# A change to a kernel

A Trainium2 kernel in raw Bass. Each change is traced through the code before it is run; then its result is given, and at the end why.

## The inputs

From the reference program:

~~~python
D_MODEL = 1024
BATCH = 1
SEQ = 256
DEPTH = 4
DEC_BATCH = 8
DEC_SEQ = 4
PAST_LEN = 2048
PAGE_SIZE = 128
N_MIXERS = 3
LAYER_MIXER = tuple(i % N_MIXERS for i in range(DEPTH))
N_GDN = LAYER_MIXER.count(0)
N_MLA = LAYER_MIXER.count(1)
N_MLSTM = LAYER_MIXER.count(2)
GDN_HEADS = D_MODEL // 128
GDN_DK = 128
GDN_DV = 128
GDN_CONV = 4
GDN_CHUNK = 64
GDN_QKV = GDN_HEADS * (2 * GDN_DK + GDN_DV)
GDN_Z = GDN_HEADS * GDN_DV
MLA_HEADS = D_MODEL // 128
MLA_NOPE = 128
MLA_ROPE = 64
MLA_V = 128
MLA_Q_RANK = 3 * D_MODEL // 8
MLA_KV_RANK = D_MODEL // 4
MLA_SCALE = (MLA_NOPE + MLA_ROPE) ** -0.5
ROPE_THETA = 10000.0
Q_BLOCK = 128
ML_HEADS = 4
ML_DK = D_MODEL // (2 * ML_HEADS)
ML_DV = D_MODEL // ML_HEADS
ML_CHUNK = 64
ML_QK = ML_HEADS * ML_DK
ML_V = ML_HEADS * ML_DV
D_FF = ((8 * D_MODEL // 3 + 127) // 128) * 128
EPS = 1e-6
kernel_name = 'hybrid_gdn_mla_mlstm_macaron_step'
~~~

The reference program's inputs, by name, type and shape:

~~~text
x_prompt: float32 [1, 256, 1024]
x_sample: float32 [8, 4, 1024]
state_gdn_S: float32 [2, 8, 8, 128, 128]
state_gdn_conv: float32 [2, 8, 3, 3072]
cache_mla_latent: float32 [1, 160, 128, 256]
cache_mla_rope: float32 [1, 160, 128, 64]
state_mlstm_C: float32 [1, 8, 4, 128, 256]
state_mlstm_n: float32 [1, 8, 4, 128]
state_mlstm_m: float32 [1, 8, 4]
page_table: int32 [8, 16]
norm_gains: float32 [4, 6, 1024]
w_ffn_up: float32 [4, 2, 1024, 5632]
w_ffn_down: float32 [4, 2, 2816, 1024]
gdn_w_in: float32 [2, 1024, 4112]
gdn_conv_w: float32 [2, 4, 3072]
gdn_a_log: float32 [2, 8]
gdn_dt_bias: float32 [2, 8]
gdn_norm_w: float32 [2, 128]
gdn_w_out: float32 [2, 1024, 1024]
mla_w_in: float32 [1, 1024, 704]
mla_q_norm: float32 [1, 384]
mla_kv_norm: float32 [1, 256]
mla_w_uq: float32 [1, 384, 1536]
mla_w_ukv: float32 [1, 256, 2048]
mla_w_out: float32 [1, 1024, 1024]
mlstm_w_in: float32 [1, 1024, 3080]
mlstm_i_bias: float32 [1, 4]
mlstm_f_bias: float32 [1, 4]
mlstm_w_out: float32 [1, 1024, 1024]
~~~

## The kernel

This version passes the check below. Parts that the changes do not touch are left out, as marked.

~~~python
from contextlib import ExitStack
import numpy as np
import concourse.bass as bass
from concourse import mybir
F32 = mybir.dt.float32
F32R = mybir.dt.float32r
I32 = mybir.dt.int32
ALU = mybir.AluOpType
ACT = mybir.ActivationFunctionType
AX = mybir.AxisListType
P = 128
D = 1024
KC = D // P
SEQ = 256
# ... lines 15 to 23 left out
CH = 64
# ... lines 25 to 33 left out
LV = 6
# ... lines 35 to 38 left out
def tables():
    def pack(items):
        cols, at, n = [], {}, 0
        for name, a in items:
# ... lines 43 to 46 left out
            cols.append(full)
        return np.concatenate(cols, axis=1), at
# ... lines 49 to 51 left out
    start_g = start_s | ((tok < SEQ) & (tok % CH == 0))
    start_m = start_s | (tok == 0)
    rows = lambda a: np.tile(a.astype(np.float32), (8, 1))
    ck, ci = np.arange(P)[:, None] % CH, np.arange(CH)[None, :]
# ... lines 56 to 59 left out
    gdn = [("mask", np.concatenate([add(ck <= ci), add(ck < ci)], axis=1)),
# ... lines 61 to 63 left out
           ("id2", (ck == ci).astype(np.float32)), ("sid", (st_k == st_i).astype(np.float32))]
    for l in range(1, LV):
# ... lines 66 to 75 left out
           ("eye", np.eye(LH, dtype=np.float32)), ("seq", np.tile(seqcol, (4, 1)))]
    half = ROPE // 2
    inv = (10000.0 ** (-np.arange(half, dtype=np.float32) / half)).astype(np.float32)
    pos = np.where(tok < SEQ, tok, PAST + (tok - SEQ) % NT).astype(np.float32)
    ang = (inv[:, None] * pos[None, :]).astype(np.float32)
    causal = np.where(i <= j, 0.0, NEG).astype(np.float32)
    own = np.full((NS, NB, NS), NEG, np.float32)
    for b in range(NB):
        for r in range(NS):
            own[r, b, b * NT:b * NT + r % NT + 1] = 0.0
    mla = [("cos", np.concatenate([np.cos(ang)] * 2)), ("sin", np.concatenate([-np.sin(ang), np.sin(ang)])),
           ("own", own.reshape(NS, NB * NS)), ("causal", np.concatenate([causal, 0 * causal, causal], axis=1)),
           ("fold", np.tile(np.eye(NS, dtype=np.float32), (4, 1))),
           ("norm", np.tile(np.array([[EPS * QR / D, EPS * KVR / D, EPS * EPS]], np.float32), (P, 1)))]
    base = [("ident", np.eye(P, dtype=np.float32)), ("turn", np.eye(P, CH, dtype=np.float32)), ("ones", np.ones((P, P), np.float32))]
    return {"c_base": pack(base), "c_gdn": pack(gdn), "c_mla": pack(mla), "c_mlstm": pack(mls)}
SIGNALS = {
# ... lines 93 to 103 stand in the diff
    "mla": dict(
        a_tab_in=32, a_pages_in=16, a_tok_out=96, a_lat_in0=512, a_lat_in1=512, a_lat_in2=512, a_lat_in3=512, a_wk_turned=4, a_css=2,
        a_k_done=4, a_v_done=4, a_ql_done=1, a_tok_turned=1, a_sc_done=8, a_p_turned=8,
        a_pv_done=8, a_own_done=1, a_lat_turned=80, a_ssc_done=8, a_sp_turned=8, a_spv_done=8, a_st_turned=1, a_c_turned=1,
        a_po_done=1, a_ol_done=1, a_ol_turned=1, a_so_done=1, a_so_turned=1, a_craw=3,
        a_csq=3, a_act_seq=2, a_croot=2, a_cq_hi=3, a_q_evac=4, a_v=4, a_ql=1, a_p=8, a_pt=8, a_o_hi=8,
        a_ev_a=40, a_ev_d=40, a_sp=8, a_spt=8, a_own_p=1, a_ce=1, a_wkt=4, a_cqn=3, a_ckv=1, a_cq_split=3, a_dve_seq=36,
        a_kr=1, a_q_cos=4, a_q=4, a_k=4, a_qz=1, a_qr2=1, a_olt=1, a_olf=2, a_s_hi=1,
        a_tok=1, a_pm=8, a_max=8, a_pn=8, a_o_low=8, a_o_split=1, a_own_m=1, a_own_s=1, a_smax=8,
        a_sol=8, a_cd=1, a_c=1, a_cb=2, a_po=1, a_so=1,
    ),
    "mlstm": dict(
        l_tab_in=80, l_c_in0=16, l_c_in1=16, l_c_in2=16, l_c_in3=16, l_c_out0=48, l_c_out1=64, l_rows_out=64,
        l_n_turned=2, l_col=1, l_sk=1, l_d=4, l_kk=4, l_ns=1, l_num=2, l_kt=2, l_cp=4, l_u=32, l_ot=5, l_zt=4,
        l_kq=4, l_v=4, l_o=6, l_o_normed=3, l_o_last=2, l_act_seq=1, l_lnp=1, l_lwi=1, l_colx=1, l_ws=1, l_w=4, l_hs=1, l_hn=8, l_cpe=4, l_sg=4,
        l_o_hi=6, l_n_out=1, l_c0_saved=16,
# ... lines 120 to 171 left out
def trunk(nc, a, subs):
# ... lines 173 to 187 left out
    def sem(name):
        name = place[here[0]][name][0] if name in place.get(here[0], {}) else name
        if name not in sems:
            sems[name] = ctx.enter_context(nc.semaphore(name))
        return sems[name]
    def before(name):
        return place[here[0]][name][1] if name in place.get(here[0], {}) else 0
    def once(eng, name, v):
        eng.wait_ge(sem(name), v + before(name))
    with ctx:
# ... lines 198 to 205 left out
        base = sb("base", [P, 2 * P + CH])
        ident, swapped, ones = base[:, 0:P], base[:, CH:CH + P], base[:, P + CH:2 * P + CH]
# ... lines 208 to 214 left out
        psum = ctx.enter_context(nc.psum_tensor("psum", [P, 8, 512], F32))
# ... lines 216 to 277 left out
        def act_split_half(act, u, part):
            half = slice(H * part, H * part + H)
# ... lines 280 to 291 left out
        def pe_unit(pe, u, outs, hi, lo, start, stop, i=0, ready=None, late=0, leave=None):
# ... lines 293 to 295 left out
            for m, out in enumerate(outs):
                if late and m == 1:
                    pe.wait_ge(ln_done, late)
                c = slice(m * P, min((m + 1) * P, n))
# ... lines 300 to 348 left out
        def pe_filled(pe, u, bank, count, cols=T):
            pe.wait_ge(hi_ready, u + 1)
            buf = w_hi[slot(u)]
            for _ in range(count):
                pe.matmul(psum[:, bank, 0:cols], buf[:, 0:P], buf[:, 256:256 + cols], start=True, stop=True)
# ... lines 354 to 387 left out
        first_half, last_half = slice(0, H), slice(H, KC)
# ... lines 389 to 508 left out
        def dve_update(dve, n):
            dve.wait_ge(r_ready, 2 * n + 2)
            t = sem("x_term")
            def chunk(i):
                w_ = KC // cuts(n + 1)
                c = slice(w_ * i, w_ * i + w_)
# ... lines 515 to 604 left out
        def dve_ffn(dve, n):
            u0, f0 = ubase[n], nffn[n] * PAIRS
            def pair(j, i, first=False, second=False):
# ... lines 608 to 623 left out
                sl = slice(2 * j, 2 * j + 2) if isinstance(i, int) else bass.ds(4 * i + 2 * j, 2)
# ... lines 625 to 641 left out
        SP, PE, ACTE, DVE, POOL = {"ffn": sp_ffn}, {"ffn": pe_ffn}, {"ffn": act_ffn}, {"ffn": dve_ffn}, {}
        token_tiles = [(slice(0, P), a["x_prompt"][0, 0:P, :], a["y_prompt"][0, 0:P, :]),
                       (slice(P, 2 * P), a["x_prompt"][0, P:2 * P, :], a["y_prompt"][0, P:2 * P, :]),
                       (slice(SEQ, T), a["x_sample"].rearrange("b t d -> (b t) d"),
# ... lines 646 to 653 left out
        if any(q[0] == "gdn" for q in subs):
# ... lines 655 to 664 left out
            ident_r, mask_r = carve_r("g_identr", [P, P]), carve_r("g_maskr", [P, 2 * CH])
# ... lines 666 to 675 left out
            M2 = [carve(f"g_m2{g}", [P, 4, 2, 2, CH]) for g in range(2)]
            B = [carve(f"g_b{g}", [P, 8, CH]) for g in range(2)]
            X = [carve(f"g_x{g}", [P, 8, CH]) for g in range(2)]
            XT = [carve(f"g_xt{g}", [P, 8, CH]) for g in range(2)]
# ... lines 680 to 693 left out
            R = [flat_f[:, 512 * g:512 * g + 512].rearrange("p (q i) -> p q i", q=8) for g in range(2)]
# ... lines 695 to 706 left out
            WT = nc.alloc_sbuf_tensor_at("g_wt", [P, 2, 2, 8, CH], F32, offset=free_at + 4 * karea)
            U = nc.alloc_sbuf_tensor_at("g_u", [P, 2, 2, 4, P], F32, offset=free_at + 4 * varea)
            KQM = [[nc.alloc_sbuf_tensor_at(f"g_kqm{g}{q}", [P, 4, NB, 2, NS], F32,
                                            offset=split_at + 4 * UNIT * (NSPL * (1 - g) + q)) for q in range(NSPL)] for g in range(2)]
            xspare = [nc.alloc_sbuf_tensor_at(f"g_xn{q}", [P, KC * T], F32, offset=xn_at + 4 * KC * T * q) for q in range(2)]
            flat2 = lambda v: v[:].rearrange("p k t -> p (k t)")
            slots = [flat2(y), flat2(sq), xspare[0][:], xspare[1][:]]
            S0 = [slots[h // 2][:, h % 2 * 1024:h % 2 * 1024 + 1024].rearrange("p (b e) -> p b e", b=NB) for h in range(HG)]
            KDs, RHS, Ys, Os = (v[:, 2048:2304].rearrange("p (g e) -> p g e", g=2) for v in slots)
            q4 = qkv[:].rearrange("p (a h) t -> p a h t", a=3)
        def gt(name):
            o, n, r = table["c_gdn"][name]
            return gtab[0:r, o:o + n]
        rows8 = lambda r: y[0:HG, r, :]
        smp = lambda v: v[..., SEQ:T]
        tile = lambda p: slice(p * P, (p + 1) * P)
# ... lines 723 to 729 stand in the diff
        quarter = lambda q: slice(q * NS, (q + 1) * NS)
        def sp_gdn(sp, n):
            gi, u0 = subs[n][2], ubase[n]
            for u in range(u0, u0 + NRAW):
                sp_unit(sp, u)
            once(sp, "unit_used", u0)
            sp.dma_start(gtab[:], a["c_gdn"]).then_inc(sem("g_tab_in"), 16)
            sp.dma_start(gsm[:, 0:1], a["gdn_dt_bias"][gi].rearrange("(h o) -> h o", o=1)).then_inc(sem("g_tab_in"), 16)
            sp.dma_start(gsm[:, 1:2], a["gdn_a_log"][gi].rearrange("(h o) -> h o", o=1)).then_inc(sem("g_tab_in"), 16)
            sp.dma_start(crow[:], a["state_gdn_conv"][gi].rearrange("b j c -> (b j) c")).then_inc(sem("g_conv_in"), 16)
            for u in range(u0 + NRAW, u0 + 17 + 2):
                sp_unit(sp, u)
                if u == u0 + 10:
                    state_in(sp, gi, (2, 3))
            once(sp, "g_trow_ready", 6)
            sp.dma_start(a["gdn_conv_p"][gi, 0], trow[0:3, :]).then_inc(sem("g_conv_out"), 16)
            sp.dma_start(a["gdn_conv_s"][gi].rearrange("b j c -> (b j) c"), trow[3:27, :]).then_inc(sem("g_conv_out"), 16)
            sp.wait_ge(unit_used, u0 + 17)
# ... lines 748 to 754 stand in the diff
            once(sp, "g_d", 2)
            once(sp, "g_s1", 1)
            once(sp, "g_t", 1)
            state_in(sp, gi, (0,))
            once(sp, "g_t", 2)
            state_in(sp, gi, (1,))
            once(sp, "g_s5", 2)
            for u in range(u0 + 19, u0 + 21):
                sp_unit(sp, u)
            once(sp, "g_conv_out", 32)
            for g in (1, 0):
                for hh in range(4):
                    h = 4 * g + hh
                    once(sp, ("g_s_new", "g_s_odd")[hh % 2], 4 * (1 - g) + 3 + hh // 2)
                    sp.dma_start(a["gdn_S_s"][gi, :, h].rearrange("b d e -> d b e"), S0[h]).then_inc(sem(f"g_s_out{g}"), 16)
            once(sp, "g_s", 8)
# ... lines 771 to 777 left out
        def pool_gdn(pool, n):
# ... lines 779 to 788 left out
            once(pool, "g_colc", 1)
# ... lines 790 to 796 left out
            for g in (1, 0):
                pool.tensor_tensor(Ym[:, g], Ys[:, g, None, :].to_broadcast([P, NB, P]),
                                   gt("seq")[:, :, None].to_broadcast([P, NB, P]), ALU.mult).then_inc(sem("g_ym"), 1)
            once(pool, "g_s0d", 8)
            def added(k):
                g, half, hh = 1 - k // 8, k // 4 % 2, k % 4
                once(pool, "g_ssu_copied", k // 2 + 1)
# ... lines 804 to 822 left out
        def pe_gdn(pe, n):
            gi, u0 = subs[n][2], ubase[n]
            pe_enter(pe, n, [(0, psum[:, m, 0:T], tile(m)) for m in range(2)] + [(1, psum[0:32 + HG, 4, 0:T], slice(0, 32 + HG))])
            once(pe, "g_conv_in", 16)
            for k in range(3 * HG):
                last = pe.transpose(psum[:, 6 + k // 12, (k % 12) * 24:(k % 12) * 24 + 24],
                                    crow[:, k * P:(k + 1) * P], ident[0:24, 0:24])
            last.then_inc(sem("g_hist_turned"), 1)
            for t in range(1, GDN_TURNS):
                if t >= 2:
                    once(pe, "g_evac", t - 1)
                b = 2 * (t % 2)
                pe_unit(pe, u0 + 1 + t, [psum[:, b, 0:T], psum[:, b + 1, 0:T]], xn(xn_hi), xn(xn_lo), True, True)
                if 6 <= t < 10:
                    squares_summed(pe, t - 6)
                elif t == 10:
                    gate_cols(pe)
            z_tile(pe, n, 4)
            decays(pe, 0)
            products(pe, 0)
            decays(pe, 1)
            z_tile(pe, n, 5)
# ... lines 845 to 853 stand in the diff
            inverse_x(pe, 1)
            sample_pairs(pe)
            inverse_z(pe, 2)
            sample_small(pe, 0)
            inverse_x(pe, 2)
            turned(pe, 0)
            sample_small(pe, 1)
            inverse_z(pe, 3)
            turned(pe, 1)
            inverse_x(pe, 3)
            turned(pe, 2)
            sample_small(pe, 2)
            inverse_z(pe, 4)
            turned(pe, 3)
            sample_old(pe, n, 1)
            inverse_x(pe, 4)
            turned(pe, 4)
# ... lines 871 to 882 left out
            for k in range(6):
                if k == 4:
                    once(pe, "g_ssu_copied", 8)
# ... lines 886 to 892 left out
            for g in range(2):
                once(pe, "g_o_split", 3 * g + 3)
                for m in range(2):
                    out, c = psum[:, m, 0:T], slice(m * P, (m + 1) * P)
# ... lines 897 to 902 left out
        def squares_summed(pe, j):
# ... lines 904 to 906 left out
            for h in (2 * j, 2 * j + 1):
                for a_ in range(2):
                    out = psum[96:96 + HG, 7, 0:T] if a_ else psum[64:64 + 2 * HG, 6, 0:T]
                    last = pe.matmul(out, gt("pickcol")[:, (15 - h if a_ else 7 - h):23 - h], SQ[:, a_, h, :],
# ... lines 911 to 913 left out
        def gate_cols(pe):
            once(pe, "g_rows", 2)
            once(pe, "g_egx", 1)
            once(pe, "g_gate_read", 2)
            once(pe, "g_ssr", 1)
            stacked, pick = y[0:STACK, GG, :], ident[0:STACK, :].rearrange("r (k a h) -> r k a h", k=4, a=4)
            for p in range(2):
                pe.matmul(psum[:, 4, 64 * p:64 * p + 32], stacked[:, tile(p)], pick[:, :, 0:2, 0:4], start=True, stop=True)
                for e in range(2):
                    pe.matmul(psum[halves(e), 4, 64 * p + 32:64 * p + 64], stacked[:, chunk(p, 1 - e)], pick[:, :, 0:2, 4:8],
# ... lines 924 to 944 left out
        def tails_turned(pe, r):
# ... lines 946 to 948 left out
            for q in (2 * r, 2 * r + 1):
                if q >= 2:
                    once(pe, "g_trow_ready", q - 1)
# ... lines 952 to 954 left out
        def decays(pe, g):
            if g == 0:
                once(pe, "g_tabr", 1)
                once(pe, "g_evac", GDN_TURNS)
            else:
                once(pe, "g_colc", 1)
            for k in range(2):
                bank = psum[:, DBANK[g][k], :]
                pe.matmul(bank.rearrange("q (n i) -> q n i", n=4), ident_r[:], mask_r[:, None, :].to_broadcast([P, 4, 2 * CH]),
                          start=True, stop=False)
                for hh in range(2):
                    h = 4 * g + 2 * k + hh
                    for e in range(2):
                        rows = y[0:HG, GG:GG + 2, 0:SEQ].rearrange("h a (p t) -> h p a t", p=2)[:, :, :, halves(e ^ g)]
                        out = bank[halves(e), hh * 256:hh * 256 + 256].rearrange("q (p a i) -> q p a i", p=2, a=2)
                        last = pe.matmul(out, gt("eye")[:, h:h + 1].to_broadcast([HG, CH]), rows, start=False, stop=hh == 1)
            last.then_inc(sem("g_d"), 1)
        def products(pe, g):
            if g == 0:
                once(pe, "g_silu", 8)
            else:
                once(pe, "g_m2", 1)
            for hh in range(4):
                for p in range(2):
                    for e in range(2):
                        out = psum[halves(e), KQBANK[hh // 2], hh % 2 * 256 + p * P:hh % 2 * 256 + p * P + P]
# ... lines 981 to 983 left out
        def turned(pe, t):
            g, p, v = t // 4, t // 2 % 2, t % 2
            if t == 0:
                once(pe, "g_s_kv", 1)
# ... lines 988 to 990 left out
            elif t < 6:
                once(pe, "g_tk", t // 2 + 1)
            for hh in range(4):
                if g == 0:
                    last = pe.transpose(psum[:, TBANK[t], hh * P:(hh + 1) * P], q4[:, 1 + v, hh, tile(p)], ident)
                else:
                    for e in range(2):
                        last = pe.matmul(psum[halves(e), TBANK[t], hh * P:(hh + 1) * P], q4[:, 1 + v, 4 + hh, chunk(p, 1 - e)],
                                         ident, start=True, stop=True)
            last.then_inc(sem("g_t"), 1)
        def sample_pairs(pe):
# ... lines 1002 to 1005 left out
            for g in range(2):
                for hh in range(4):
                    out = psum[quarter(hh), 0, g * 64:g * 64 + 64].rearrange("q (a i) -> q a i", a=2)
                    pe.matmul(out, gt("eye")[:, 4 * g + hh:4 * g + hh + 1].to_broadcast([HG, NS]), smp(y[0:HG, GG:GG + 2, :]),
                              start=False, stop=g == 1)
            for g in range(2):
                for hh in range(4):
                    out = psum[quarter(hh), 0, P + g * 64:P + g * 64 + 64].rearrange("q (a i) -> q a i", a=2)
                    last = pe.matmul(out, smp(q4[:, 1, 4 * g + hh, :]), smp(q4[:, 0:2, 4 * g + hh, :]), start=True, stop=True)
            last.then_inc(sem("g_s1"), 1)
            for v in range(2):
                for g in range(2):
                    for hh in range(4):
                        c = 256 * v + g * P
                        last = pe.matmul(psum[quarter(hh), 1, c:c + P], smp(q4[:, 1 + v, 4 * g + hh, :]), ident,
                                         start=True, stop=True)
            last.then_inc(sem("g_s1"), 1)
# ... lines 1023 to 1033 stand in the diff
            for g in range(2):
# ... lines 1035 to 1058 stand in the diff
                for hh in range(4):
                    c = P * 2 + 64 * k + g * NS
                    lhsT = (XTs, Bs, Rs)[k]
                    rhs = (gt("sid")[quarter(hh), :], Xs[quarter(hh), g, :], XTs[quarter(hh), g, :])[k]
                    last = pe.matmul(psum[quarter(hh), 0, c:c + NS], lhsT[quarter(hh), g, :], rhs, start=True, stop=True)
            last.then_inc(sem(f"g_s{2 + k}"), 1)
        def sample_old(pe, n, g):
            once(pe, "g_kqm", 2 - g)
            once(pe, "g_s_xt2", 1)
            once(pe, f"g_s_in{g}", 64)
            for t in range(2):
                for b in range(NB):
                    for hh in range(4):
                        c = 256 * t + g * P
                        last = pe.matmul(psum[quarter(hh), 0, c:c + P], KQM[g][slot(ubase[n] + 16)][:, hh, b, t, :], S0[4 * g + hh][:, b, :],
                                         start=b == 0, stop=b == NB - 1)
            last.then_inc(sem("g_s5"), 1)
        def sample_solved(pe):
            once(pe, "g_s_rhs", 1)
            once(pe, "g_tv", 3)
            for g in range(2):
                for hh in range(4):
                    last = pe.matmul(psum[quarter(hh), 1, g * P:(g + 1) * P], XTs[quarter(hh), g, :], RHS[quarter(hh), g, :],
                                     start=True, stop=True)
            last.then_inc(sem("g_s6"), 1)
        def sample_output(pe):
            once(pe, "g_s_y", 1)
            for g in range(2):
                for hh in range(4):
                    last = pe.matmul(psum[quarter(hh), 1, 256 + g * P:256 + (g + 1) * P], M2s[quarter(hh), g, 0, :],
# ... lines 1089 to 1095 stand in the diff
                for hh in range(4):
                    for e in range(2):
                        last = pe.matmul(psum[halves(e), UBANK[g][p], hh * P:(hh + 1) * P],
                                         XT[g][halves(e), 2 * hh + p, :], Vb[halves(e), g, p, hh, :], start=True, stop=True)
                last.then_inc(sem("g_u"), 1)
            if g == 1:
                once(pe, "g_ue", 1)
            for hh in range(4):
                for p in range(2):
                    for e in range(2):
                        q = 2 * hh + p
                        last = pe.matmul(psum[:, WBANK[g][e], q * CH:(q + 1) * CH], Kb[halves(e), g, p, hh, :],
                                         XT[g][halves(e), q, :], start=True, stop=True)
                        if q == 7:
                            last.then_inc(sem("g_w"), 1)
        def sample_update(pe, ks):
            for k in ks:
# ... lines 1113 to 1116 left out
                else:
                    once(pe, ("g_s_new", "g_ssu_copied")[k % 2], k // 2)
                pe.matmul(psum[:, k % 2, :].rearrange("q (b e) -> q b e", b=4), KDs[quarter(hh), g, :],
                          Ym[quarter(hh), g, 4 * half:4 * half + 4, :], start=True, stop=True).then_inc(sem("g_ssu"), 1)
        def chain(pe, c):
# ... lines 1122 to 1125 left out
            else:
                once(pe, "g_s", 2 * c)
                for hh in range(4):
                    for g in range(2):
                        last = pe.matmul(psum[halves(e ^ g), SUBANK[g], hh * P:(hh + 1) * P], WT[:, g, e, 2 * hh + p, :],
                                         S[:, 4 * g + hh, :], start=True, stop=True)
                        if hh == 3:
                            last.then_inc(sem("g_ws"), 1)
                if c == 2:
                    once(pe, "g_qe", 2)
                for hh in range(4):
                    for g in range(2):
                        last = pe.matmul(psum[halves(e ^ g), QSBANK[g], hh * P:(hh + 1) * P], q4[:, 0, 4 * g + hh, chunk(p, e)],
                                         S[:, 4 * g + hh, :], start=True, stop=True)
                        if e == 1 and hh == 3:
                            last.then_inc(sem("g_qs"), 1)
                sample_update(pe, range(4 * c, 4 * c + 2))
                once(pe, "g_y", 2 * c)
            for hh in range(4):
                for g in range(2):
                    last = pe.matmul(psum[:, SUBANK[g], hh * P:(hh + 1) * P], KD[halves(e ^ g), g, p, hh, :],
                                     U[halves(e ^ g), g, p, hh, :], start=True, stop=True)
                    if hh == 3:
                        last.then_inc(sem("g_su"), 1)
            if c == 2:
                once(pe, "g_o", 2)
                once(pe, "g_ay_copied", 2)
            for hh in range(4):
                for g in range(2):
                    last = pe.matmul(psum[halves(e ^ g), AYBANK[g], hh * P:(hh + 1) * P], M2[g][halves(e ^ g), hh, p, 0, :],
                                     U[halves(e ^ g), g, p, hh, :], start=True, stop=True)
                    if e == 1 and hh == 3:
                        last.then_inc(sem("g_ay"), 1)
# ... lines 1159 to 1161 left out
        def outputs_turned(pe, k):
# ... lines 1163 to 1173 left out
            last.then_inc(sem("g_ot"), 1)
        def act_gdn(act, n):
# ... lines 1176 to 1209 left out
            def decay(g):
                once(act, "g_d", g + 1)
                for hh in range(4):
                    for p in range(2):
                        c = 8 * p + 4 * g + hh
                        last = act.activation(M2[g][:, hh, p].rearrange("q a i -> q (a i)"),
                                              psum[:, DBANK[g][hh // 2], hh % 2 * 256 + p * P:hh % 2 * 256 + p * P + P],
                                              ACT.Exp, bias=BIAS[:, c:c + 1])
                last.then_inc(sem("g_dt"), 1)
            def tail_rows(q):
                once(act, "g_tail_turned", q + 1)
                act.activation(trow[:, 512 * q:512 * q + 512], psum[0:27, 2 + q % 2, :], ACT.Copy
                               ).then_inc(sem("g_trow_ready"), 1)
            def x_copy(l, g):
                once(act, "g_x_done", 2 * l + g + 1)
                act.activation(X[g][:].rearrange("q n i -> q (n i)"), psum[:, XBANK[g], :], ACT.Copy).then_inc(sem("g_x"), 1)
# ... lines 1226 to 1228 left out
                for hh in range(4):
                    c = 8 * p + 4 * g + hh
                    last = act.activation(Vb[:, g, p, hh, :], psum[:, TBANK[t], hh * P:(hh + 1) * P], ACT.Copy,
                                          scale=CE[:, 0, c:c + 1])
                last.then_inc(sem("g_tv"), 1)
            def z_silu(j):
                if j < 2:
                    once(act, "g_evac", GDN_TURNS)
                else:
                    once(act, "g_z_in", 2 * j - 2)
                act.activation(gz[:, 2 * j:2 * j + 2, :], gz[:, 2 * j:2 * j + 2, :], ACT.Silu).then_inc(sem("g_zs"), 1)
            act.preload_act_table_set("natural_log_exp_and_others")
            once(act, "g_colc", 1)
            act.activation(LK[:], KINDS[:, 6, :], ACT.Ln, bias=eps_t[:, 0:1]).then_inc(sem("g_lk"), 1)
            once(act, "g_e", 1)
            act.activation(CE[:], CE[:], ACT.Exp).then_inc(sem("g_ce"), 1)
# ... lines 1245 to 1255 stand in the diff
            once(act, "g_s1", 1)
            for g in range(2):
                last = act.activation(M2s[:, g].rearrange("q a i -> q (a i)"), psum[:, 0, 64 * g:64 * g + 64], ACT.Exp,
                                      bias=BIAS[:, 16 + g:17 + g])
            last.then_inc(sem("g_dts"), 1)
            once(act, "g_s2", 1)
            act.activation(Xs[:].rearrange("q g i -> q (g i)"), psum[:, 0, 256:320], ACT.Copy).then_inc(sem("g_s_x"), 1)
            x_copy(2, 0)
            x_copy(2, 1)
            act.preload_act_table_set("silu_and_others")
            z_silu(0)
            z_silu(1)
            once(act, "g_conv_out", 32)
            once(act, "g_ce", 1)
            v_scaled(1)
            x_copy(3, 0)
# ... lines 1272 to 1282 left out
            for g in range(2):
                if g == 1:
                    once(act, "g_s6", 1)
                    act.activation(Ys, psum[:, 1, 0:256].rearrange("q (g e) -> q g e", g=2), ACT.Copy).then_inc(sem("g_s_y"), 1)
                for p in range(2):
                    once(act, "g_u", 2 * g + p + 1)
# ... lines 1289 to 1302 left out
            def hi(k):
# ... lines 1304 to 1307 left out
                cols = slice(SEQ, T) if p is None else tile(p)
                act.activation(xn_hi[:, 4 * g:4 * g + 4, cols], FT[k], ACT.Copy
                               ).then_inc(sem("g_o_hi"), 1)
            def update_copied(k):
                once(act, "g_ssu", k + 1)
                if k > 4:
                    once(act, "g_s_odd", k // 2 - 1)
                act.activation(SSU[k // 2 % 2], psum[:, 1, :], ACT.Copy).then_inc(sem("g_ssu_copied"), 1)
            def q_scaled(p):
                for g in range(2):
                    once(act, "g_qs", 2 * p + g + 1)
                    for hh in range(4):
                        c = 8 * p + 4 * g + hh
                        rows = slice(0, P) if p else halves(1 - g)
# ... lines 1322 to 1324 left out
            def squared(p, g, heads=range(4), whole=True):
                once(act, "g_o", 2 * p + g + 1)
                if p == 0:
                    once(act, "g_ay_copied", g + 1)
# ... lines 1329 to 1337 left out
            once(act, "g_su", 2)
# ... lines 1339 to 1344 left out
            root(0, slice(16, 18))
# ... lines 1346 to 1350 left out
            for g in range(2):
                once(act, "g_ay", g + 1)
                act.activation(O[halves(g), g, 0].rearrange("q h e -> q (h e)"), psum[halves(g), AYBANK[g], :], ACT.Copy
                               ).then_inc(sem("g_ay_copied"), 1)
# ... lines 1355 to 1359 left out
            root(1, slice(0, 8))
# ... lines 1361 to 1365 left out
            root(2, slice(8, 16))
# ... lines 1367 to 1401 left out
        def dve_gdn(dve, n):
# ... lines 1403 to 1444 left out
            dve.tensor_copy(mask_r[:], gt("mask"))
            dve.tensor_copy(smask_r[:], gt("smask")).then_inc(sem("g_tabr"), 1)
# ... lines 1447 to 1464 left out
            for t in range(1, GDN_TURNS):
                i, was = GDN_ORDER[t], GDN_ORDER[t - 1]
                if t == 10:
                    once(dve, "g_ss", 2)
                    step(dve.tensor_copy(y[64:64 + 2 * HG, GG, :], psum[64:64 + 2 * HG, 6, 0:T]))
                    dve.tensor_copy(y[96:96 + HG, GG, :], psum[96:96 + HG, 7, 0:T]).then_inc(sem("g_ssr"), 1)
# ... lines 1471 to 1477 left out
                elif t == 3:
                    once(dve, "g_egl", 1)
                    dve.tensor_tensor(gsm[:, 16:112].rearrange("h (c k) -> h c k", c=12),
                                      gsm[:, 4:16, None].to_broadcast([HG, 12, HG]),
                                      gt("eye")[:, None, :].to_broadcast([HG, 12, HG]), ALU.mult).then_inc(sem("g_egx"), 1)
# ... lines 1483 to 1488 left out
            dve.tensor_copy(COLS[:, 144:240], psum[:, 4, 144:240]).then_inc(sem("g_colc"), 1)
# ... lines 1490 to 1493 left out
            def decayed(g):
                once(dve, "g_dt", g + 1)
                once(dve, "g_kq", g + 1)
                for k in range(2):
                    m2 = M2[g][:, 2 * k:2 * k + 2].rearrange("q h p a i -> q (h p a i)")
                    last = dve.tensor_tensor(m2, psum[:, KQBANK[k], :], m2, ALU.mult)
                last.then_inc(sem("g_m2"), 1)
                once(dve, "g_m2", g + 1)
                step(dve.tensor_tensor(B[g][:], gt("id2")[:, None, :].to_broadcast([P, 8, CH]),
                                       M2[g][:, :, :, 1, :].rearrange("q h p i -> q (h p) i"), ALU.subtract))
                dve.tensor_tensor(XT[g][:], B[g][:], gt("first")[:, None, :].to_broadcast([P, 8, CH]), ALU.mult
                                  ).then_inc(sem("g_xt"), 1)
            def z_evacuated(t):
                if t % 2 == 0:
                    once(dve, "g_zt", t // 2 - 1)
                else:
                    dve.wait_ge(unit_used, u0 + 14 + t // 2)
                dve.tensor_tensor(gz[:, t, :], psum[:, t % 2, 0:T], rr[:, 0, :], ALU.mult).then_inc(sem("g_z_in"), 1)
            def masked_z(l):
                for g in range(2):
                    once(dve, "g_z_done", 2 * (l - 1) + g + 1)
                    dve.tensor_tensor(R[g], psum[:, ZBANK[g], :].rearrange("q (n i) -> q n i", n=8),
# ... lines 1516 to 1522 stand in the diff
                once(dve, "g_t", t + 1)
                cols = slice(8 * p + 4 * g, 8 * p + 4 * g + 4)
                for k, dst in ((1, Kb), (2, KD)):
                    last = dve.tensor_tensor(dst[:, g, p], four(psum[:, TBANK[t], :]),
                                             CE[:, k, cols, None].to_broadcast([P, 4, P]), ALU.mult)
                last.then_inc(sem("g_tk"), 1)
            once(dve, "g_colc", 1)
            once(dve, "g_lk", 1)
            stt(out=BIAS[:], in0=gg, scalar=-1.0, in1=LK[:], op0=ALU.mult, op1=ALU.subtract)
            stt(out=CE[:, 0], in0=LK[:], scalar=0.5, in1=lnb, op0=ALU.mult, op1=ALU.add)
            dve.tensor_copy(CE[:, 3], gg)
            dve.tensor_tensor(CE[:, 2], ed, LK[:], ALU.subtract)
            dve.tensor_tensor(CE[:, 1], lnb, gg, ALU.add).then_inc(sem("g_e"), 1)
            dve.tensor_scalar(QE[:], ssq, EPS * P, EPS * EPS * P, ALU.mult, ALU.add)
            z_evacuated(4)
            decayed(0)
            z_evacuated(5)
# ... lines 1540 to 1545 stand in the diff
            once(dve, "g_s1", 1)
            once(dve, "g_dts", 1)
            m2s = M2s[:].rearrange("q g a i -> q (g a i)")
            step(dve.tensor_tensor(m2s, psum[:, 0, P:2 * P], m2s, ALU.mult))
            step(dve.tensor_tensor(Bs[:], gt("sid")[:, None, :].to_broadcast([P, 2, NS]), M2s[:, :, 1, :], ALU.subtract))
            dve.tensor_tensor(XTs[:], Bs[:], gt("sfirst")[:, None, :].to_broadcast([P, 2, NS]), ALU.mult).then_inc(sem("g_s_xt"), 1)
            masked_z(2)
            once(dve, "g_s1", 2)
            once(dve, "g_ce", 1)
            dve.tensor_tensor(KDs, two(psum[:, 1, 0:256]), sc(2), ALU.mult)
            dve.tensor_tensor(RHS, two(psum[:, 1, 256:512]), sc(0), ALU.mult).then_inc(sem("g_s_kv"), 1)
            xt_copy(2)
            once(dve, "g_s3", 1)
            dve.tensor_tensor(Rs[:], psum[:, 0, 320:384].rearrange("q (g i) -> q g i", g=2),
                              gt("slevel")[:, None, :].to_broadcast([P, 2, NS]), ALU.mult).then_inc(sem("g_s_r"), 1)
            once(dve, "g_conv_out", 32)
            k_scaled(0)
            masked_z(3)
            xt_copy(3)
            k_scaled(2)
            masked_z(4)
            xt_copy(4)
# ... lines 1568 to 1570 left out
            xt_copy(5)
# ... lines 1572 to 1574 left out
            once(dve, "g_s_kv", 1)
            dve.tensor_tensor(RHS, RHS, Ys, ALU.subtract).then_inc(sem("g_s_rhs"), 1)
            for g in range(2):
                for e in range(2):
                    once(dve, "g_w", 2 * g + e + 1)
                    dve.tensor_copy(WT[:, g, e ^ g].rearrange("q n i -> q (n i)"), psum[:, WBANK[g][e], :]).then_inc(sem("g_we"), 1)
            once(dve, "g_s7", 1)
            dve.tensor_tensor(Os, Os, two(psum[:, 1, 256:512]), ALU.add).then_inc(sem("g_s_o"), 1)
            def updated(k):
                g, half, hh = 1 - k // 8, k // 4 % 2, k % 4
                once(dve, "g_ssu", k + 1)
# ... lines 1586 to 1592 left out
            def gated(k):
                p, g = (None, None, 0, 0, 1, 1)[k], k % 2
                once(dve, "g_ot", k + 1)
                src = psum[:, OBANK[k], 0:P] if p is None else psum[:, OBANK[k], :]
                cols = slice(SEQ, T) if p is None else tile(p)
                stt(out=FT[k], in0=four(src), scalar=vec[:, V_GN + gi:V_GN + gi + 1], in1=gz[:, 4 * g:4 * g + 4, cols],
                    op0=ALU.mult, op1=ALU.mult).then_inc(sem("g_f"), 1)
            def low(k):
                p, g = (None, None, 0, 0, 1, 1)[k], k % 2
                once(dve, "g_o_hi", OUT_ORDER.index(k) + 1)
                cols = slice(SEQ, T) if p is None else tile(p)
                dve.tensor_tensor(xn_lo[:, 4 * g:4 * g + 4, cols], FT[k],
                                  xn_hi[:, 4 * g:4 * g + 4, cols].bitcast(F32), ALU.subtract).then_inc(sem("g_o_split"), 1)
            def state_added(c, g):
                once(dve, "g_su", 2 * c + g + 1)
# ... lines 1608 to 1614 left out
            for c in range(4):
                p, e = c // 2, c % 2
                if c > 0:
                    for g in range(2):
                        once(dve, "g_ws", 2 * (c - 1) + g + 1)
                        yv = U[halves(e ^ g), g, p]
                        dve.tensor_tensor(yv, yv, four(psum[halves(e ^ g), SUBANK[g], :]), ALU.subtract).then_inc(sem("g_y"), 1)
# ... lines 1622 to 1624 left out
                if c == 0:
                    updated(0)
                    mean(0, slice(16, 18))
                if e == 1:
                    for g in range(2):
                        once(dve, "g_ay", 2 * p + g + 1)
                        once(dve, "g_qe", 2 * p + g + 1)
                        rows = slice(0, P) if p else halves(1 - g)
                        dve.tensor_tensor(O[rows, g, p], O[rows, g, p], four(psum[rows, AYBANK[g], :]), ALU.add
                                          ).then_inc(sem("g_o"), 1)
                if c == 2:
                    mean(1, slice(0, 8))
# ... lines 1637 to 1641 left out
            mean(2, slice(8, 16))
# ... lines 1643 to 1664 left out
        def gates(dve, step):
# ... lines 1666 to 1672 left out
            step(dve.tensor_tensor_scan(rows8(GG), gt("keep"), rows8(AB), 0.0, ALU.mult, ALU.add))
            g64 = rows8(GG)[:, 0:SEQ].rearrange("h (c i) -> h c i", i=CH)
            g4 = smp(rows8(GG)).rearrange("h (b t) -> h b t", b=NB)
            dve.tensor_copy(gsm[:, 4:8, None], g64[:, :, CH - 1:CH])
            dve.tensor_copy(gsm[:, 8:16, None], g4[:, :, NT - 1:NT]).then_inc(sem("g_gl"), 1)
            dve.tensor_tensor(rows8(GB), rows8(GG), rows8(LNB), ALU.add).then_inc(sem("g_rows"), 1)
        def gate_ends(dve):
            ends = y[64:64 + HG, GG, :]
            g64 = rows8(GG)[:, 0:SEQ].rearrange("h (c i) -> h c i", i=CH)
            g4 = smp(rows8(GG)).rearrange("h (b t) -> h b t", b=NB)
            dve.tensor_tensor(ends[:, 0:SEQ].rearrange("h (c i) -> h c i", i=CH),
                              g64[:, :, CH - 1:CH].to_broadcast([HG, 4, CH]), g64, ALU.subtract)
            dve.tensor_tensor(smp(ends).rearrange("h (b t) -> h b t", b=NB),
                              g4[:, :, NT - 1:NT].to_broadcast([HG, NB, NT]), g4, ALU.subtract).then_inc(sem("g_rows"), 1)
# ... lines 1687 to 1695 left out
        if any(q[0] == "mlstm" for q in subs):
# ... lines 1697 to 1722 left out
            LFT = [lf[:, 512 * k:512 * k + 512].rearrange("p (h i) -> p h i", h=4) for k in range(4)]
            LFS = [lf[:, 2048 + P * g:2048 + P * g + P].rearrange("p (h i) -> p h i", h=4) for g in range(2)]
# ... lines 1725 to 1791 left out
        def pe_mlstm(pe, n):
            u0 = ubase[n]
            pe_enter(pe, n, [(0, psum[:, m, 0:T], tile(m)) for m in range(2)] + [(1, psum[0:32 + LH, 4, 0:T], slice(0, 32 + LH))])
            once(pe, "l_tab_in", 80)
            pe.transpose(psum[:, 6, 0:NB * LH], nrow[:], ident[0:NB * LH, 0:NB * LH]).then_inc(sem("l_n_turned"), 1)
            for i in range(1, 8):
# ... lines 1798 to 1805 left out
                else:
                    pe.wait_ge(lo_ready, u + 1)
                    wh, wl = wview(w_hi[slot(u)], u), wview(w_lo[slot(u)], u)
                    for t, (cols, _, _) in enumerate(token_tiles):
                        out = psum[0:cols.stop - cols.start, b + t // 2, (t % 2) * LC:(t % 2 + 1) * LC]
                        for k in range(KC):
                            pe.matmul(out, xn_hi[:, k, cols], wh[:, k, :], start=k == 0, stop=False)
                            pe.matmul(out, xn_hi[:, k, cols], wl[:, k, :], start=False, stop=False)
                            last = pe.matmul(out, xn_lo[:, k, cols], wh[:, k, :], start=False, stop=k == KC - 1)
# ... lines 1815 to 1850 left out
            for g in range(2):
                if g == 1:
                    once(pe, "l_o_split", 6)
                for m in range(2):
                    if g == 0 and m == 1:
                        once(pe, "l_o_last", 2)
                    out, c = psum[:, m, 0:T], slice(m * P, (m + 1) * P)
# ... lines 1858 to 1995 left out
        def act_mlstm(act, n):
# ... lines 1997 to 2072 left out
            def high(k):
                it, g = l_item(k)
                once(act, "l_f", k + 1)
                src, cols = (LFS[g], slice(SEQ, T)) if it is None else (LFT[2 * it + g], tile(it))
                act.activation(xn_hi[:, 4 * g:4 * g + 4, cols], src, ACT.Copy).then_inc(sem("l_o_hi"), 1)
# ... lines 2078 to 2093 left out
        def dve_mlstm(dve, n):
# ... lines 2095 to 2232 left out
            def low(k):
                it, g = l_item(k)
                once(dve, "l_o_hi", k + 1)
                src, cols = (LFS[g], slice(SEQ, T)) if it is None else (LFT[2 * it + g], tile(it))
                dve.tensor_tensor(xn_lo[:, 4 * g:4 * g + 4, cols], src, xn_hi[:, 4 * g:4 * g + 4, cols].bitcast(F32),
# ... lines 2238 to 2379 left out
        def pe_mla(pe, n):
# ... lines 2381 to 2385 left out
            for out, c in ((psum[:, 7, 0:T], slice(0, P)), (psum[0:ROPE, 6, 0:T], slice(P, P + ROPE))):
# ... lines 2387 to 2412 left out
            for i in range(4):
# ... lines 2414 to 2421 left out
                for j, (c0, m) in enumerate(((0, P), (P, ROPE), (192, P), (192 + P, ROPE))):
# ... lines 2423 to 2427 left out
                    for k in range(3):
                        if i == 0 and j == 0:
                            once(pe, "a_cq_split", k + 1)
                        c = slice(c0, c0 + m)
# ... lines 2432 to 2459 left out
            for t, (cols, _, _) in enumerate(token_tiles):
                m = cols.stop - cols.start
                for k in range(2):
                    pe.transpose(psum[0:m, 6 + k, t * P:(t + 1) * P], ckvT[:, k, cols], ident)
            once(pe, "a_kr", 1)
            once(pe, "a_v", 1)
            for t, (cols, _, _) in enumerate(token_tiles):
                last = pe.transpose(psum[0:cols.stop - cols.start, 0, t * ROPE:(t + 1) * ROPE], krT[:, cols],
# ... lines 2468 to 2499 left out
        def head_scores(pe, h):
            if h > 0:
                once(pe, "a_pm", h)
            for i in range(2):
                out = psum[:, 5, i * P:i * P + (i + 1) * P]
                qs = slice(i * P, (i + 1) * P)
# ... lines 2506 to 2515 left out
        def head_attend(pe, h):
            once(pe, "a_pt", h + 1)
            out, vh = psum[:, 3, :], slice(h * P, (h + 1) * P)
# ... lines 2519 to 2577 left out
        def samples_folded(pe):
# ... lines 2579 to 2588 left out
            for e in range(2):
                half = slice(e * KVR, (e + 1) * KVR)
# ... lines 2591 to 2724 left out
        def dve_mla(dve, n):
# ... lines 2726 to 2772 left out
            for k in range(2):
                rs = slice(k * P, (k + 1) * P)
# ... lines 2775 to 2878 left out
        def pe_load(pe):
# ... lines 2880 to 2885 left out
            for t, (cols, _, _) in enumerate(token_tiles):
                m = cols.stop - cols.start
# ... lines 2888 to 2900 left out
        def load_half(eng, copy, t, h):
            cols = token_tiles[t][0]
            eng.wait_ge(x_turned, 2 * t + h + 1)
            copy(x[:, H * h:H * h + H, cols], psum[:, 2 * t + h, :].rearrange("p (k t) -> p k t", k=H)).then_inc(x_loaded, 1)
# ... lines 2905 to 2909 left out
        def pe_rows(pe):
            def turn(src, bank, t, h, done):
                cols = token_tiles[t][0]
                for q in range(H):
                    last = pe.transpose(psum[0:cols.stop - cols.start, bank, q * P:(q + 1) * P], src[:, H * h + q, cols], ident)
                last.then_inc(done, 1)
            def sums(src, first, last):
                for t, (cols, _, _) in enumerate(token_tiles):
                    ins = pe.matmul(psum[0:cols.stop - cols.start, 5, t:t + 1], src[:, cols], ones[:, 0:1],
# ... lines 2919 to 2938 left out
        def _(sp):
            sp.dma_start(base[:], a["c_base"]).then_inc(sem("base_in"), 16)
            for t, (cols, src, _) in enumerate(token_tiles):
                sp.dma_start(xin(t)[0:cols.stop - cols.start], src).then_inc(sem(f"x_in{t}"), 16)
# ... lines 2943 to 2949 left out
            for t, (cols, _, dst) in enumerate(token_tiles):
                for h in range(2):
                    part = slice(512 * h, 512 * h + 512)
                    sp.wait_ge(row_done, 2 * t + h + 1)
                    sp.dma_start(dst[:, part], rows[0:cols.stop - cols.start, t, part]).then_inc(sem("y_stored"), 16)
# ... lines 2955 to 3061 left out
~~~

## The check

Each version is built for the chip and then run in the instruction-level simulator with its race detector on. The run must end, and the outputs must be finite and agree with the reference within bounds. A version can fail by a data race, a semaphore race, a deadlock, NaN or inf, wrong values, a read of memory that it has not written, or a refusal by the build. The simulator fills memory that was never written with NaN and refuses most reads of bytes that still belong to an earlier tile. The race detector takes semaphore waits and drains, with what follows from them, as order. Queue order serves between TensorE's matmuls and transposes, except in the row-tile case below; on another engine it does not order a compute instruction's write after an earlier compute instruction's read, whatever the distance. It also counts as data races, when nothing orders them, two engines on one PSUM bank and 32-partition quadrant, reads included; two matmuls from different row tiles of one tiling mode into one bank and quadrant; and two Pool instructions in which different Q7 cores both read or both write the same 16 partitions, the cores being counted from each operand's start partition. A wait on an engine's compute instruction covers its earlier compute instructions. Most reads of SBUF or PSUM bytes last written under another tensor's name are refused, padding included.

## Change 1, to the kernel above

~~~diff
--- before.py
+++ after.py
@@ -93,11 +93,11 @@
     "gdn": dict(
         g_tab_in=48, g_conv_in=16, g_conv_out=32, g_s_in0=64, g_s_in1=64, g_s_out0=64, g_s_out1=64, g_sp_out=16,
         g_hist_turned=1, g_tail_turned=6, g_ss=2, g_cols=1, g_zt=2, g_zs=4, g_d=2, g_kq=2, g_t=8, g_s1=2, g_s2=1, g_s3=1, g_s4=1, g_s5=2,
-        g_s6=1, g_s7=1, g_x_done=10, g_z_done=10, g_xt_done=10, g_u=4, g_w=4, g_ws=6, g_qs=4, g_su=8, g_ay=4, g_ot=6, g_ssu=16, g_ssu_copied=8, g_ay_copied=2,
+        g_s6=1, g_s7=1, g_x_done=10, g_z_done=10, g_xt_done=12, g_u=4, g_w=4, g_ws=6, g_qs=4, g_su=8, g_ay=4, g_ot=6, g_ssu=16, g_ssu_copied=8, g_ay_copied=2,
         g_evac=14, g_silu=12, g_sq=8, g_act_seq=4, g_lnp=1, g_alog=1, g_egl=1, g_lk=1, g_ce=1, g_trow_ready=6, g_dt=2,
         g_dts=1, g_tv=4, g_x=10, g_s_x=1, g_s_xt2=1, g_s_y=1, g_ue=4, g_qe=4, g_ms=5, g_ro=3, g_on=3, g_on_d=1, g_on_p=2, g_o_hi=6,
         g_dve_seq=12, g_hist_in=10, g_tap=12, g_tapped=24, g_z_in=4, g_hist=1, g_cbuf_half=2, g_cbuf_set=1, g_conv=12, g_tail=12, g_gate_read=2, g_abs=1, g_gl=1,
-        g_rows=2, g_egx=1, g_ssr=1, g_colc=1, g_tabr=1, g_e=1, g_m2=2, g_xt=12, g_tk=4, g_s_xt=1, g_s_kv=1, g_s_r=1, g_s_rhs=1,
+        g_rows=2, g_egx=1, g_ssr=1, g_colc=1, g_tabr=1, g_e=1, g_m2=2, g_xt=14, g_tk=4, g_s_xt=1, g_s_kv=1, g_s_r=1, g_s_rhs=1,
         g_s_o=1, g_r=10, g_we=4, g_y=6, g_s=8, g_o=4, g_mq=3, g_f=6, g_o_split=6, g_s_new=8, g_s_odd=8,
         g_zero=2, g_kqm=2, g_s0d=8, g_ym=2, g_se=6,
     ),
@@ -723,7 +723,7 @@
         chunk = lambda p, e: slice(p * P + e * CH, p * P + e * CH + CH)
         LNB, GG, GB, SP_, AB = 0, 1, 2, 4, 6
         STACK, OUT_ORDER = 96 + HG, (2, 4, 0, 3, 5, 1)
-        DBANK, KQBANK, ZBANK, XBANK, XTBANK = ((2, 3), (4, 5)), (6, 7), (2, 6), (4, 5), (3, 7)
+        DBANK, KQBANK, ZBANK, XBANK, XTBANK = ((2, 3), (4, 5)), (6, 7), (2, 6), (4, 5), (7, 3)
         TBANK, UBANK, WBANK = (1, 1, 1, 1, 1, 1, 4, 5), ((2, 4), (3, 7)), ((5, 6), (0, 2))
         SUBANK, QSBANK, AYBANK, OBANK = (4, 5), (2, 6), (3, 7), (2, 6, 4, 5, 3, 7)
         halves = lambda e: slice(e * CH, (e + 1) * CH)
@@ -748,7 +748,7 @@
             state_in(sp, gi, (4,))
             once(sp, "g_x_done", 3)
             state_in(sp, gi, (5,))
-            once(sp, "g_xt_done", 2)
+            once(sp, "g_xt_done", 4)
             state_in(sp, gi, (6,))
             once(sp, "g_z_done", 4)
             state_in(sp, gi, (7,))
@@ -845,9 +845,9 @@
             tails_turned(pe, 0)
             products(pe, 1)
             tails_turned(pe, 1)
-            inverse_first(pe, 0)
             z_tile(pe, n, 6)
             tails_turned(pe, 2)
+            inverse_first(pe, 0)
             inverse_first(pe, 1)
             inverse_z(pe, 1)
             z_tile(pe, n, 7)
@@ -1023,11 +1023,18 @@
         def inverse_first(pe, g):
             once(pe, "g_xt", g + 1)
             once(pe, "g_dt", 2)
+            if g == 1:
+                once(pe, "g_trow_ready", 6)
             for q in range(8):
+                cols = slice(q * CH, (q + 1) * CH)
                 for e in range(2):
-                    last = pe.matmul(psum[halves(e), XBANK[g], q * CH:(q + 1) * CH], XT[g][halves(e), q, :],
-                                     gt("id2")[halves(e), :], start=True, stop=True)
-            last.then_inc(sem("g_x_done"), 1)
+                    turned_ = pe.matmul(psum[halves(e), XBANK[g], cols], XT[g][halves(e), q, :], gt("id2")[halves(e), :],
+                                        start=True, stop=True)
+                for e in range(2):
+                    moved = pe.matmul(psum[halves(1 - e), XTBANK[g], cols], gt("id2")[halves(e), :], XT[g][halves(e), q, :],
+                                      start=True, stop=True)
+            turned_.then_inc(sem("g_x_done"), 1)
+            moved.then_inc(sem("g_xt_done"), 1)
         def inverse_z(pe, l):
             if l == 1:
                 once(pe, "g_trow_ready", 6)
@@ -1035,24 +1042,26 @@
                 once(pe, "g_x", 2 * (l - 1) + g + 1)
                 for q in range(8):
                     for e in range(2):
-                        last = pe.matmul(psum[halves(e), ZBANK[g], q * CH:(q + 1) * CH], B[g][halves(e), q, :],
+                        last = pe.matmul(psum[halves(1 - e), ZBANK[g], q * CH:(q + 1) * CH], B[g][halves(e), q, :],
                                          X[g][halves(e), q, :], start=True, stop=True)
                 last.then_inc(sem("g_z_done"), 1)
         def inverse_x(pe, l):
             for g in range(2):
-                once(pe, "g_xt", 2 * (l - 1) + g + 1)
+                once(pe, "g_xt", 2 * l + g + 1)
                 once(pe, "g_r", 2 * (l - 1) + g + 1)
+                for q in range(8):
+                    cols = slice(q * CH, (q + 1) * CH)
+                    for e in range(2):
+                        there = halves(1 - e)
+                        if l < LV - 1:
+                            made = pe.matmul(psum[halves(e), XBANK[g], cols], XT[g][there, q, :], R[g][there, q, :],
+                                             start=True, stop=True)
+                        home = halves(e) if l == LV - 1 else there
+                        made_t = pe.matmul(psum[home, XTBANK[g], cols], R[g][there, q, :], XT[g][there, q, :],
+                                           start=True, stop=True)
                 if l < LV - 1:
-                    for q in range(8):
-                        for e in range(2):
-                            last = pe.matmul(psum[halves(e), XBANK[g], q * CH:(q + 1) * CH], XT[g][halves(e), q, :],
-                                             R[g][halves(e), q, :], start=True, stop=True)
-                    last.then_inc(sem("g_x_done"), 1)
-                for q in range(8):
-                    for e in range(2):
-                        last = pe.matmul(psum[halves(e), XTBANK[g], q * CH:(q + 1) * CH], R[g][halves(e), q, :],
-                                         XT[g][halves(e), q, :], start=True, stop=True)
-                last.then_inc(sem("g_xt_done"), 1)
+                    made.then_inc(sem("g_x_done"), 1)
+                made_t.then_inc(sem("g_xt_done"), 1)
         def sample_small(pe, k):
             once(pe, ("g_s_xt", "g_s_x", "g_s_r")[k], 1)
             for g in range(2):
@@ -1089,7 +1098,7 @@
                                      Ys[quarter(hh), g, :], start=True, stop=True)
             last.then_inc(sem("g_s7"), 1)
         def solved(pe, g):
-            once(pe, "g_xt", 2 * (LV - 1) + g + 1)
+            once(pe, "g_xt", 2 * LV + g + 1)
             once(pe, "g_tv", 4)
             once(pe, "g_tk", 4)
             for p in range(2):
@@ -1245,11 +1254,9 @@
             decay(0)
             decay(1)
             act_split(act, u0 + 17)
-            for q in range(4):
+            for q in range(6):
                 tail_rows(q)
             x_copy(0, 0)
-            tail_rows(4)
-            tail_rows(5)
             x_copy(0, 1)
             x_copy(1, 0)
             x_copy(1, 1)
@@ -1516,7 +1523,7 @@
                                       gt(f"level{l}")[:, None, :].to_broadcast([P, 8, CH]), ALU.mult).then_inc(sem("g_r"), 1)
             def xt_copy(l):
                 for g in range(2):
-                    once(dve, "g_xt_done", 2 * (l - 1) + g + 1)
+                    once(dve, "g_xt_done", 2 * l + g + 1)
                     dve.tensor_copy(XT[g][:].rearrange("q n i -> q (n i)"), psum[:, XTBANK[g], :]).then_inc(sem("g_xt"), 1)
             def k_scaled(t):
                 g, p = t // 4, t // 2 % 2
@@ -1540,6 +1547,7 @@
             decayed(1)
             dve_split(dve, u0 + 17)
             z_evacuated(6)
+            xt_copy(0)
             masked_z(1)
             z_evacuated(7)
             xt_copy(1)
~~~

### Trace

1. Hunks in order.
 - `SIGNALS`: `g_xt_done` 10 to 12, `g_xt` 12 to 14.
 - `XTBANK` from (3, 7) to (7, 3): PSUM banks.
 - `sp_gdn`: the wait before `state_in(..., (6,))` goes from `g_xt_done` 2 to 4.
 - `pe_gdn`: `inverse_first(pe, 0)` moves behind `z_tile(6)` and `tails_turned(2)`.
 - `inverse_first`: besides the turned copy into `XBANK[g]`, a `moved` copy of `XT[g]` into `XTBANK[g]`, other half; `g_trow_ready` 6 for g = 1.
 - `inverse_z`: output in `halves(1 - e)` of `ZBANK[g]`.
 - `inverse_x`: reads `XT` and `R` in `there`; two products interleaved; the wait on `g_xt` is 2 higher.
 - `solved`: `g_xt` 2*LV+g+1.
 - `act_gdn`: six `tail_rows` before `x_copy(0, 0)`.
 - `xt_copy`: wait index 2*l+g+1; new `xt_copy(0)` between `z_evacuated(6)` and `masked_z(1)`.

2. Counts. LV = 6, so l runs 1 to 5. `g_xt_done`: `inverse_first` gives 1, 2 and `inverse_x(l)` gives 2l+1, 2l+2, ending at 12. `g_xt`: `decayed` gives 1, 2; `xt_copy(l)` gives 2l+3, 2l+4, so `xt_copy(0)` gives 3, 4 and `xt_copy(5)` gives 13, 14. `inverse_x(1)` waits for 3 and 4, `inverse_x(3)` for 7 and 8, `inverse_x(5)` for 11 and 12: always the copy one level down. `solved` waits for 13 and 14. `g_x_done` keeps 2 + 4*2 = 10. The constants agree. The SP wait for 4 is met by `inverse_x(1)`, the event that 2 named before.

3. Is the algebra kept? After `inverse_first`, `X` lies in `halves(e)` and the moved `XT` in `halves(1-e)`, since id2 transposed times `XT` is `XT`. `inverse_z` takes `B` and `X` in `halves(e)` and puts Z in `halves(1-e)`; `masked_z` multiplies all 128 rows by a level table. Its construction is left out, so equal halves in it are not confirmed. `made` uses `XT` and `R` in `there` and lands in `halves(e)`, beside `B`. `made_t` lands in `there` for l = 1 to 4 and in `halves(e)` for l = 5, where `solved` reads it with `Vb` and `Kb` of `halves(e)`. Both operands of every matmul start on the same partition. Nothing wrong shows here.

4. Do different row tiles meet in one bank and quadrant? In `inverse_first` each half of `XBANK[g]` gets row tile e only, and each half of `XTBANK[g]` the opposite tile only. `inverse_x(1)` then writes `halves(e)` of `XBANK[g]` from the other row tile. That comes after `g_r`, which follows `g_z_done`, which follows `inverse_z`'s wait on `g_x`, the ACT copy of the earlier contents. For `XTBANK`, the `g_xt` wait before each `inverse_x` follows the DVE copy, at the switch in l = 5 as well. Closed by semaphores.

5. Does `xt_copy(0)` overwrite `XT[g]` under PE's reads? Its wait is met by the last `moved`, issued after the last `turned_`. The Trainium skill's TensorE page states that MATMULs complete in program order, so all reads have ended. In `inverse_x`, `made_t` likewise follows the last `made`.

6. Deadlock? PE: `tails_turned(2)` needs `g_trow_ready` 3 and 4, which ACT gives after the first four tails; `inverse_first(1)` needs 6, which needs only `tails_turned(2)`, already issued. DVE stops in `xt_copy(0)` for `g_xt_done` 1 and 2, which need `g_xt` 2 from `decayed(1)`, earlier on DVE. `z_evacuated(6)` comes before it and `z_tile(6)` is earlier on PE. No cycle shows.

7. Bank 3, now `XTBANK[1]`: tails with odd q use it through `psum[0:27, 2 + q % 2, :]`. `inverse_first(1)` waits for `g_trow_ready` 6, so every tail has been read. `decay(0)` read bank 3 too; `g_dt` 2 covers it. Closed.

8. Bank 7, now `XTBANK[0]`: who used it last before `inverse_first(0)`? `KQBANK` is (6, 7), and `products(pe, 1)` writes both banks after `g_m2` 1. The reader is `decayed(1)` on DVE: `dve.tensor_tensor(m2, psum[:, KQBANK[k], :], m2, ALU.mult)`, which at k = 1 reads bank 7 on all 128 partitions. The read ends with `g_m2` 2, and `g_xt` 2 comes later still.
 `inverse_first(pe, 0)` waits `once(pe, "g_xt", g + 1)`, that is `g_xt` 1, and `g_dt` 2. `g_xt` 1 is incremented in `decayed(0)`, which read the first contents of bank 7, those of `products(0)`. `g_dt` 2 is an ACT increment from `decay(1)`, and `decayed(1)` itself begins with that wait. Neither covers the second read of bank 7.

9. Can the instructions now in front of `inverse_first(0)` supply the order? DVE runs `z_evacuated(4)`, `decayed(0)`, `z_evacuated(5)`, `decayed(1)`, `dve_split(u0 + 17)`, `z_evacuated(6)`. `z_tile(6)` goes to bank 0, whose previous reader is `z_evacuated(4)`; `g_z_in` 1 or 2 is reached before `decayed(1)`, and 3 would need `z_tile(6)` itself. Its unit is u0+16, because `z_evacuated(7)` waits for `unit_used` u0+17; the split printed after `decayed(1)` is that of unit u0+17. The body of `z_tile` is left out, but no need for `decayed(1)` appears.
 `tails_turned(2)` waits for `g_trow_ready` 3 and 4, from ACT. ACT's printed path is `decay(1)`, `act_split(u0 + 17)`, then tails that wait for `g_tail_turned`, a PE count; none of these lines waits on `g_m2` or on `g_xt`. Some lines of `tails_turned` and the body of `act_split` are left out; nothing printed makes either follow `decayed(1)`.

10. What then happens: the first `moved` of `inverse_first(0)` writes bank 7, partitions 64 to 127, and the next partitions 0 to 63, while `decayed(1)` may still be to read the group 1 products there. The PSUM page of the Trainium skill says that a TensorE write and a VectorE read on one bank and quadrant at once raise PSUM_COLLISION, and that the guard must be a semaphore by bank and quadrant. A late DVE read would also take `XT` values for products. Either way the two accesses are unordered.

11. Remaining banks. The g = 0 write to bank 4 is covered by `g_dt` 2, since `decay(1)` was its reader; bank 5 for g = 1 likewise. `ZBANK[1]` = 6 is written after `inverse_first(1)`, which waited for `g_xt` 2, so `decayed(1)` is over. `solved(1)` writes banks 3 and 7 after `g_xt` 14, which covers both final `xt_copy` reads. `solved(0)` uses 2, 4, 5 and 6, so the bank swap does not touch it.

12. Weighing. Counts, halves, row tiles and progress hold on the printed lines. One fault stands: bank 7 is written by `inverse_first(0)` behind `g_xt` 1, while its last reader, `decayed(1)`, is not known to be done before `g_m2` 2. The missing order is independent of timing unless an unseen line supplies it. The forecast is a data race between PE and DVE on PSUM bank 7.

Verdict before the run: it fails with a data race (chance of passing: 9 in 100).

### Result

The version failed with a data race.

~~~text
PsumBankConflict: PSUM bank conflict (core 0): PE WRITE(psum) and the earlier DVE READ(psum) both use PSUM bank 7, partitions 64-95, and nothing orders them: the earlier instruction is DVE instruction #296 and engine PE is only synchronized with DVE instructions through #293.
Prior Instruction I-22956 : DVE TensorTensor out=[dt.float32@g_m21_76_set+512:[[1024, 128], [1, 512]]] in=[dt.float32@psum_set+3584:[[4096, 128], [1, 512]], dt.float32@g_m21_76_set+512:[[1024, 128], [1, 512]]] op=AluOpType.mult  update:S[mix73]++1
Current Instruction I-5136 :  PE Matmult out=[dt.float32@psum_set+265728:[[4096, 64], [1, 64]]] in=[dt.float32@g_xt0_81_set:[[512, 64], [1, 64]], dt.float32@g_tab_58_set+288:[[1071, 64], [1, 64]]] start_tensor_calc=True stop_tensor_calc=True tile_size=(64, 64) tile_position=(0, 64) 
~~~

## Trying a fix

Steps 8 and 10 found it: DVE #296 reads `psum_set+3584`, bank 7, for `g_m21`; PE, synchronized only through #293, writes partitions 64-95 from `g_xt0`. `inverse_first(0)` must wait for `g_xt` 2, already used at g = 1; that increment follows both reads of `decayed(1)`.

~~~diff
--- before.py
+++ after.py
@@ -1022,5 +1022,5 @@
             last.then_inc(sem("g_s1"), 1)
         def inverse_first(pe, g):
-            once(pe, "g_xt", g + 1)
+            once(pe, "g_xt", 2)
             once(pe, "g_dt", 2)
             if g == 1:
~~~

`g_xt` 2 comes after the bank 7 read on DVE, so the write is ordered. `decayed(1)` needs `g_kq` 2 and `g_dt` 2; `products(1)` is already issued on PE, and `decay(1)` does not need `inverse_first`, so no cycle shows. Counts stay as they are. Left-out lines, a hidden level-table mismatch or another bank conflict remain the risk; the printed lines favour a pass. Chance of passing: 84 in 100.

The patched version passed the check.

The run confirms the order on bank 7; the patched version was not run on a chip. The wait cures the fault, but with more order than bank 7 needs. "must wait for `g_xt` 2" is too strong: `g_m2` 2, given at the read itself, would also do. Given up is the overlap of `inverse_first(0)` with the two DVE operations of `decayed(1)` that build `B[1]` and `XT[1]`. No other printed place shows the slip.

## Why change 1 failed

The PSUM page of the Trainium skill gives the deciding rule: two engines that use one bank and quadrant need an order, guarded by a semaphore. By that page an overlap on a chip raises `PSUM_COLLISION` and corrupts data; whether the timing overlaps there was not tried. Before the change `inverse_first` wrote only banks 4 and 5. Bank 7 was `XTBANK[1]`, first written in that role by `inverse_x(1)` after `g_xt` 2.

The trace in hindsight. The forecast was right. Step 8 decided it: `g_xt` 1 and `g_dt` 2 leave the second read of bank 7 uncovered. Step 10 named the `moved` write to partitions 64 to 127; the message reports the quadrant 64-95 of it. Step 9 rested in part on the left-out bodies of `z_tile`, `tails_turned` and `act_split`; the message settles that nothing there orders `decayed(1)`. Step 3 left the rows of the level tables unconfirmed; the patched version passes with the same half-swapping, which settles that doubt for the check. The trace named no second fault.

To carry over. When a change moves or adds an access to a PSUM bank, find the last earlier access, read or write, by each other engine to the same bank and quadrant, and check that the waits in front of the new access, with what follows from them, put it after that one. Here `g_xt` 1, given in `decayed(0)`, does not cover the later read in `decayed(1)`.
